# A change to a kernel

A Trainium2 kernel in raw Bass. Each change is traced through the code before it is run; then its result is given, and at the end why.

## The inputs

From the reference program:

~~~python
D_MODEL = 1024
BATCH = 1
SEQ = 512
DEPTH = 1
D_MIX = D_MODEL
D_S5 = D_MIX // 2
S5_GROUP = 16
N_S5_GROUPS = D_S5 // S5_GROUP
S5_STATE = 64
D_GDN = D_MIX - D_S5
GDN_HEAD_DIM = 128
N_GDN_HEADS = D_GDN // GDN_HEAD_DIM
CONV_WIDTH = 4
CHUNK = 64
D_IN = D_S5 + 4 * D_GDN + 2 * N_GDN_HEADS
N_EXPERT_GROUPS = 4
EXPERTS_PER_GROUP = 8
N_EXPERTS = N_EXPERT_GROUPS * EXPERTS_PER_GROUP
TOP_K_IN_GROUP = 2
D_EXPERT = D_MODEL // 4
N_MOD = 6
EPS = 1e-6
POOL_WIDTH = D_MODEL // 2
POOL_GROUPS = 4
POOL_GROUP_DIM = POOL_WIDTH // POOL_GROUPS
POOL_WINDOWS = (2, 4, 8, 16)
LRU_WIDTH = D_MODEL
LRU_HEADS = 16
LRU_HEAD_DIM = LRU_WIDTH // LRU_HEADS
RG_C = 8.0
IN_COLS = POOL_WIDTH + 2 * LRU_WIDTH + 2 * D_MODEL
N_GROUPS = 4
EXP_PER_GROUP = 4
N_EXP = N_GROUPS * EXP_PER_GROUP
TOP_K = 2
D_EXPERT_2 = D_MODEL // 2
_drawn_inputs = setup_inputs
def setup_inputs(seed=0):
    out = dict(first_inputs(seed))
    for name, value in second_inputs(seed + 1).items():
        if name != "x":
            out[name + "_2"] = value
    return out
def setup_inputs(seed=0):
    import zlib
    import numpy as np
    out = dict(_drawn_inputs(seed))
    spreads = {}
    factors = {'norm1_g': 4.548,
     'norm2_g': 3.514,
     'lam_re': 200.0,
     'lam_im': 3.611,
     'log_step': 3.437,
     's5_b_re': 6.56,
     's5_b_im': 21.31,
     's5_c_re': 4.607,
     's5_c_im': 21.588,
     'w_glu': 4.769,
     'b_glu': 55.818,
     'gdn_norm_g': 5.109,
     'norm1_g_2': 3.65,
     'pool_scale_2': 4.949,
     'conv_b_2': 2.999,
     'rg_b_r_2': 32.185,
     'rg_b_i_2': 8.0,
     'norm2_g_2': 2.743,
     'router_group_b_2': 5.149,
     'router_expert_b_2': 24.968,
     'norm_f_g_2': 22.9}
    for name, (base, spread) in spreads.items():
        noise = np.random.default_rng([zlib.crc32(name.encode()), seed]).standard_normal(out[name].shape)
        drawn = base * np.exp(spread * noise) if base else spread * noise
        out[name] = jnp.asarray(drawn.astype(out[name].dtype))
    for name, factor in factors.items():
        out[name] = (out[name] * factor).astype(out[name].dtype)
    return out
~~~

## The kernel

This version passes the check below. Parts that the changes do not touch are left out, as marked.

~~~python
from contextlib import ExitStack
import concourse.bass as bass
from concourse import mybir
F32 = mybir.dt.float32
I32 = mybir.dt.int32
U32 = mybir.dt.uint32
ALU = mybir.AluOpType
ACT = mybir.ActivationFunctionType
AX = mybir.AxisListType
P = 128
T = 512
NT = T // P
D = 1024
KD = D // P
HALF = 512
EPS = 1e-6
# ... lines 17 to 51 left out
class Experts:
    def __init__(self, tag, NE, NG, EG, HV, F, runs, slots, early, later, router, bias, gu, dn, gate, x_rows, y_rows,
# ... lines 54 to 67 left out
        rows = [tiles[4 * i:4 * i + 4] for i in range(self.NP)]
        self.units = [(x, v) for row in rows for x in dict.fromkeys(row) if x < F for v in range(HV)][0:NU]
        self.steps, self.last, self.ups, self.downs = [], [], [], []
        count = 0
        for row in rows:
# ... lines 73 to 76 left out
        for row in rows:
# ... lines 78 to 121 left out
        self.eng, self.sem, self.n = eng, sem, 0
# ... lines 123 to 126 left out
    def link(self, ins):
        self.eng.wait_ge(self.sem, self.mark(ins))
# ... lines 129 to 188 left out
def token_mixer(nc, m, d, s5, g):
    with ExitStack() as ctx:
        sem = lambda name: ctx.enter_context(nc.semaphore(f"s5_{name}"))
        buf = m.spare.rearrange("p (n t) -> p n t", n=4)
        by_time = lambda ap: ap.rearrange("p (j n) -> p n j", j=4)
        ps = m.mix_ps
# ... lines 195 to 197 left out
        to_rows, rows, bu, rotated, x_out, y_mm, gel, to_ch, ch = \
            (sem(n) for n in ("torows", "rows", "bu", "rot", "x", "ymm", "gel", "toch", "ch"))
# ... lines 200 to 240 left out
        orec, oroot, o_n, o_tr, fin = (sem(n) for n in ("orec", "oroot", "on", "otr", "fin"))
        b_rows, g_cols = m.big[0:NADA, 0:HALF], m.big[0:KD, 1536:1664]
        part = m.big[:, 2560:3584].rearrange("p (r n) -> p r n", r=2)
        fold = m.big[:, 3840:3968]
        bin_t = m.big[:, 3968:6016].rearrange("p (i r c) -> p i r c", i=NS5, r=2)
        eye2, by_row = m.big[:, 6016:6080], m.big[:, 6080:6096].rearrange("p (q r) -> p q r", r=4)
        shift, scale = m.big[:, 6096:6104], m.big[:, 6104:6112]
        squares_of_x = m.big[:, 7168:8192]
        x_n = m.big[:, 12288:14336].rearrange("p (r n) -> p r n", r=2)
        b_rep = m.spare.rearrange("p (i r c) -> p i r c", i=NS5, r=2)
        g_row, scale2 = m.mods[:, 2 * D:3 * D], m.mods[:, 4 * D:5 * D]
        late_rows = [m.mods[:, 4096:4608], m.mods[:, 3072:3584]]
        late_mods = [m.mods[:, 4096:6144], m.mods[:, 2048:4096]]
        late_bank = [ps[:, 7, :], ps[:, 6, :]]
        c_bc = m.mods[:, 3584:3840].rearrange("p (k n) -> p k n", k=KD)
        sc = m.mods[:, 4608:4928].rearrange("p (n i) -> p n i", n=20)
        c_act, skip = m.mods[:, 4928:4936], m.mods[:, 4936:4952]
        sel = m.mods[:, 4952:4960].rearrange("p (a b) -> p a b", a=2)
        ms, rstd = m.mods[:, 4960:4964], m.mods[:, 4964:4968]
        (STEP, XR, RHO1, TH, K, R, HS, SN, BRE, BIM, DEN, CR, CI, RHO, TURN, T3, T0, T1, T2, T4) = \
            (sc[:, n, :] for n in range(20))
        x_ps, tp = ps[:, 4:6, :], ps[:, 6:8, :]
        par, const, c_done, cb_done, fold_ready = sem("par"), sem("const"), sem("cact"), sem("cbc"), sem("fold")
        ev, pool_own, rows_ready, c_in = sem("ev"), sem("pool"), sem("rowsin"), sem("cin")
# ... lines 265 to 270 stand in the diff
        bias_in, g_in, mod_st, mods_in = m.late_sems
        mod_ev, scale2_r, rows_st, shift_in, gate_in = (sem(n) for n in ("modev", "scale2", "rowsst", "shin", "gatein"))
        of_pair = lambda ap: ap.rearrange("p (n h) -> p n h", h=G16)
        by_lag = lambda ap, lags: ap.rearrange("p i (k h) -> p i k h", k=lags)
        def product_of(eng, n):
            if n % 4 == 3:
                m.stream.wait_used(eng, IN0 + n // 4)
            else:
                eng.wait_ge(mm, n // 4 * 3 + n % 4 + 1)
        half_t = [slice(0, HALF // 2), slice(HALF // 2, HALF)]
        quarter = lambda ap: ap.rearrange("p (k n) -> p k n", k=4)
        first_slot, second_slot = (m.ring[:, (IN0 + n) % RING, :] for n in (1, 2))
        b_of = quarters(m.a_t)
        t1, t2, t4, s1 = (quarter(first_slot[:, n * D:(n + 1) * D]) for n in range(4))
        s2, s4 = (quarter(second_slot[:, n * D:(n + 1) * D]) for n in range(2))
        t3 = b_of[0, 1]
        v_rows = second_slot[:, 2 * D:4 * D].rearrange("p (n t) -> p n t", n=4)
        rows_at = {3: (v_rows[:, 0:2, :], v_rows[:, 2:4, :]), 4: (m.z_t[:, 0:2, :], m.z_t[:, 2:4, :])}
        both_p = lambda bank: ps[:, bank, :].rearrange("p (b t) -> p b t", b=2)
        def block_of(q, a, b):
            w = m.ring[:, (IN0 + q) % RING, :].rearrange("p (k n) -> p k n", k=KD)
            return w[:, 4 * b:4 * b + 4, 2 * a * P:2 * (a + 1) * P]
        def multiplied(eng, q, what):
            if what == "p4":
                m.stream.wait_used(eng, IN0 + q)
            else:
                eng.wait_ge(mm, 9 + 6 * (q - 3) + ("p1", "p2", "p5", "p6", "p3", "p7").index(what) + 1)
        def added_up(eng, q, what):
            eng.wait_ge(x_out, 8 + 7 * (q - 3) + ("c11", "u2", "u4", "c12", "u3", "c22", "c21").index(what) + 1)
        def moved_out(eng, q, what):
            eng.wait_ge(rows, 4 + ((3, "p1"), (4, "p1"), (4, "p5")).index((q, what)) + 1)
        def summed(eng, q, what):
            names = [(3, n) for n in ("t1", "s1", "t2", "s2", "s4", "t4", "s3", "t3")] + [(4, n) for n in ("s1", "s2", "s4", "s3")]
            eng.wait_ge(perm_own, 16 + names.index((q, what)) + 1)
        with nc.Block() as block:
            @block.sync
# ... lines 307 to 318 stand in the diff
                m.stream.load(sp, LATE[2], LATE[2] + 1)
                multiplied(sp, 4, "p3")
                sp.wait_ge(conv, 12)
                m.stream.load(sp, LATE[1], LATE[1] + 1)
                m.stream.wait_used(sp, IN0 + 4)
                sp.wait_ge(done, 10)
                m.stream.load(sp, LATE[0], LATE[0] + 1)
                m.stream.load(sp, LATE[3], LATE[7])
                m.stream.load(sp, OUT0, OUT0 + 2)
                m.stream.load(sp, LATE[7], LATE[7] + 1)
                sp.wait_ge(mod_ev, 2)
                for c in (2, 3, 0, 1):
                    sp.dma_start(d["mod_rows"][1:2, c * HALF:(c + 1) * HALF], late_rows[1][32 * c:32 * c + 1, :]).then_inc(rows_st, 16)
                sp.wait_ge(rows_st, 64)
                sp.wait_ge(scale2_r, 2)
                sp.dma_start(m.mods[:, 3 * D:4 * D], d["mod_rows"][1, D:2 * D].partition_broadcast(P)).then_inc(shift_in, 16)
                sp.dma_start(m.mods[:, 2 * D:3 * D], d["mod_rows"][1, 0:D].partition_broadcast(P)).then_inc(gate_in, 16)
                sp.wait_ge(finite, 32)
                sp.wait_ge(shift_in, 16)
                sp.wait_ge(gate_in, 16)
            @block.gpsimd
            def _(pool):
                st = Steps(pool, pool_own)
# ... lines 342 to 354 left out
                for r in range(4):
                    rows = slice(32 * r, 32 * r + 32)
                    for j in range(4):
                        to = s5.perm[rows, j, :].rearrange("p (g j h) -> p g j h", g=2, j=4)[:, :, j, :]
                        pool.tensor_copy(to, m.ident[rows, 32 * r:32 * r + 32].rearrange("p (g h) -> p g h", g=2))\
# ... lines 360 to 384 left out
                for n in range(8):
                    h, g = n // 4, 32 * (n % 4)
                    c = (8 - 4 * h + n % 4) * HALF
                    pool.dma_start(late_rows[h][g:g + 32, :], d["b_ada"][0, c:c + HALF].partition_broadcast(32)).then_inc(bias_in, 16)
                pool.dma_start(g_row, d["norm2_g"].partition_broadcast(P)).then_inc(g_in, 16)
# ... lines 390 to 426 left out
                pool.dma_start(late_mods[0], d["mod_rows"][0].partition_broadcast(P)).then_inc(mods_in, 16)
# ... lines 428 to 434 left out
            def _(dve):
# ... lines 436 to 482 left out
                st.link(dve.tensor_reduce(sel[:, 1, :], m.ident[:].rearrange("p (r c) -> p r c", r=4), AX.X, ALU.add))
                dve.wait_ge(par, 16)
                tt(by_row, over(at(m.par, "s5_d"), 4), rows_of(sel[:, 1, :], 4), ALU.mult).then_inc(skip_in, 1)
                dve.wait_ge(lam_a, 1)
                lre, lim = at(m.par, "lam_re"), at(m.par, "lam_im")
                st.link(tt(XR, lre, STEP, ALU.mult))
                st.link(tt(TH, lim, STEP, ALU.mult))
                st.link(ts(T0, TH, 1.0 / TWO_PI, None, ALU.mult))
                st.link(ts(K, T0, ROUND, -ROUND, ALU.add, ALU.add))
                st.link(tt(TURN, T0, K, ALU.subtract))
                dve.tensor_scalar(R, TURN, TWO_PI, None, ALU.mult).then_inc(lam_v, 1)
                st.link(ts(T0, XR, 1.0 / 256, None, ALU.mult))
                st.link(ts(T1, T0, 1.0 / 6, 1.0, ALU.mult, ALU.add))
                for div in (5.0, 4.0, 3.0, 2.0):
                    st.link(tt(T1, T1, T0, ALU.mult))
                    st.link(ts(T1, T1, 1.0 / div, 1.0, ALU.mult, ALU.add))
                st.link(tt(RHO1, T1, T0, ALU.mult))
                for _ in range(8):
                    st.link(stt(RHO1, RHO1, 2.0, RHO1, ALU.add, ALU.mult))
                st.link(ts(RHO, RHO1, 1.0, None, ALU.add))
                dve.wait_ge(lam_a, 2)
                st.link(tt(T0, HS, HS, ALU.mult))
                st.link(ts(T0, T0, -2.0, None, ALU.mult))
# ... lines 506 to 511 stand in the diff
                st.link(dve.reciprocal(DEN, DEN))
                st.link(tt(T0, BRE, lre, ALU.mult))
                st.link(tt(T1, BIM, lim, ALU.mult))
                st.link(tt(T0, T0, T1, ALU.add))
                st.link(tt(CR, T0, DEN, ALU.mult))
                st.link(tt(T0, BIM, lre, ALU.mult))
# ... lines 518 to 526 stand in the diff
                    st.link(tt(T1, pi(k - 1), pi(1), ALU.mult))
                    st.link(tt(pr(k), T0, T1, ALU.subtract))
                    st.link(tt(T0, pr(k - 1), pi(1), ALU.mult))
                    st.link(tt(T1, pi(k - 1), pr(1), ALU.mult))
                    st.link(tt(pi(k), T0, T1, ALU.add))
                st.link(ts(pr(1), BRE, 1.0, None, ALU.add))
                st.link(tt(pi(1), BIM, BIM, ALU.max))
                next_power(2)
                next_power(3)
                br, bi = of_pair(at(m.par, "b_re")), of_pair(at(m.par, "b_im"))
                bb = [bin_t[:, :, r, 48:64] for r in range(2)]
                tb = s5.x[:, 0, 0:256].rearrange("p (n h) -> p n h", h=G16)
                for r, (x, y, op) in enumerate(((br, bi, ALU.subtract), (bi, br, ALU.add))):
                    st.link(tt(bb[r], x, over(CR, G16), ALU.mult))
                    st.link(tt(tb, y, over(CI, G16), ALU.mult))
                    st.link(tt(bb[r], bb[r], tb, op))
                def times_power(to, re, im, k, minus):
                    st.link(tt(to(0), re, over(pr(k), G16), ALU.mult))
                    st.link(tt(tb, im, over(pi(k), G16), ALU.mult))
                    st.link(tt(to(0), to(0), tb, ALU.subtract))
                    st.link(tt(to(1), re, over(pi(k), G16), ALU.mult))
                    st.link(tt(tb, im, over(pr(k), G16), ALU.mult))
                    if minus:
# ... lines 550 to 557 left out
                dve.wait_ge(skip_ps, 1)
                dve.tensor_copy(skip[:], tp[:, 0, 0:NS5]).then_inc(skip_out, 1)
                for r in range(2):
                    st.link(dve.tensor_copy(by_lag(b_rep[:, :, r, :], 4), bb[r].unsqueeze(2).to_broadcast([P, NS5, 4, G16])))
                dve.wait_ge(folded, 2)
                st.link(dve.tensor_copy(shift, ps[:, 2, 0:8]))
                st.link(dve.tensor_copy(scale, ps[:, 2, 8:16]))
                dve.wait_ge(folded, 4)
                stt(scale, ps[:, 3, 0:8], 1.0, scale, ALU.add, ALU.mult).then_inc(scale_in, 1)
                dve.wait_ge(a_out, 2 * NT)
                dve.wait_ge(scale_in, 1)
                for k in range(KD):
                    dve.tensor_scalar(m.a_t[:, k, :], m.a_t[:, k, :], scale[:, k:k + 1], shift[:, k:k + 1], ALU.mult, ALU.add)\
                       .then_inc(a_done, 1)
                st.link(dve.tensor_reduce(s5.fold8[:], m.ident[:].rearrange("p (a e) -> p e a", a=4)[:, 0:8, :], AX.X, ALU.add))
                st.link(dve.memset(s5.w_pad[:], 0.0))
                dve.tensor_copy(s5.w_pad[:, :, 0:8], at(m.par, "w_gates").rearrange("p (k n) -> p k n", k=KD)).then_inc(padded, 1)
                cr, ci = of_pair(at(m.par, "c_re")), of_pair(at(m.par, "c_im"))
                c_lag = lambda k: (lambda r: s5.c_pow[:, :, r, G16 * k:G16 * (k + 1)])
                st.link(ts(s5.c_pow[:, :, 0, 0:G16], cr, 1.0, None, ALU.mult))
                st.link(ts(s5.c_pow[:, :, 1, 0:G16], ci, -1.0, None, ALU.mult))
                for k in (1, 2, 3):
                    st.link(times_power(c_lag(k), cr, ci, k, True))
# ... lines 581 to 586 stand in the diff
                st.link(ts(T0, TURN, 4.0, None, ALU.mult))
                st.link(ts(K, T0, ROUND, -ROUND, ALU.add, ALU.add))
                st.link(tt(s5.turn4[:], T0, K, ALU.subtract))
                st.link(tt(s5.cos, rows_of(m.t_row[:, 0:P], NS5), over(s5.turn4[:], P), ALU.mult))
                st.link(dve.tensor_scalar(s5.sin, s5.cos, ROUND, -ROUND, ALU.add, ALU.add))
                tt(s5.cos, s5.cos, s5.sin, ALU.subtract).then_inc(angle, 1)
                st.link(stt(T0, RHO1, 2.0, RHO1, ALU.add, ALU.mult))
                st.link(stt(T0, T0, 2.0, T0, ALU.add, ALU.mult))
                st.link(ts(s5.rho4[:], T0, 1.0, None, ALU.add))
                dve.wait_ge(ga, 2)
                st.link(stt(SP, AD, 0.0, SP, ALU.max, ALU.add))
                st.link(tt(v3(G), v3(SP), rows_of(EA[:, 0:NH], NT), ALU.mult))
                ts(G, G, -1.0, None, ALU.mult).then_inc(gv, 1)
                st.link(tt(eye2, m.ident[:, 0:CH], m.ident[:, CH:P], ALU.add))
                st.link(tt(s5.taps, over(skip[:], CH), rows_of(eye2, NS5), ALU.mult))
                dve.wait_ge(taps_ps, 2)
                lags = tp[:, 0:2, :].rearrange("p b (i c) -> p (b i) c", c=CH)
                for j in range(4):
                    o = s5.taps[:, :, G16 * j:CH]
                    end = stt(o, lags[:, :, 0:CH - G16 * j], sel[:, 0, j:j + 1], o, ALU.mult, ALU.add)
                    if j < 3:
                        st.link(end)
                end.then_inc(taps_r, 1)
# ... lines 610 to 665 left out
                def bounded(t):
                    rows = h4(ps[:, 4 + 3 * (t % 2), :])
# ... lines 668 to 670 left out
                    for s in half:
                        st.link(tt(h4(decay[s, t % 2, :]), rows[s, :, s], over(GC[s, 4 * t:4 * t + 4], CH), ALU.subtract))
# ... lines 673 to 709 left out
                def inverse_length(t):
                    c = slice(4 * t, 4 * t + 4)
                    dve.wait_ge(o_sq, 4 * t + 4 if t < NT - 1 else 4 * t + 2)
                    st.link(ts(NAB[:, c], AD[:, c], 1.0 / P, EPS, ALU.mult, ALU.add))
                    dve.reciprocal(NAB[:, c], NAB[:, c]).then_inc(orec, 1)
# ... lines 715 to 756 left out
                st.link(ts(length, ps[:, 4, :], EPS, None, ALU.add))
                dve.reciprocal(length, length).then_inc(rec, 1)
# ... lines 759 to 839 left out
            def _(act):
# ... lines 841 to 844 left out
                def rows_out(q):
                    act.wait_ge(to_rows, 4)
                    act.activation(m.u_t[:, q, :].rearrange("p (i n) -> p i n", i=4), to_row[:, :, q * P:(q + 1) * P], ACT.Copy)\
                       .then_inc(rows, 1)
# ... lines 849 to 870 left out
                    act.activation(channels(n, sq[:, n % 4, :]), channels(n), ACT.Square).then_inc(sqd, 1)
                def block_out(q, what):
                    bank, home, h = (0, 0, 1) if what == "p1" else (2, 1, 1)
                    multiplied(act, q, what)
                    act.activation(rows_at[q][home][:, :, half_t[h]], both_p(bank), ACT.Copy).then_inc(rows, 1)
                def decays(t):
                    act.wait_ge(diff, t + 1)
                    act.activation(decay[:, t % 2, :], decay[:, t % 2, :], ACT.Exp).then_inc(dec, 1)
                    if t >= 2:
                        act.wait_ge(qd, t - 1)
                    act.activation(eg[:, t % 2, :], ps[:, 4 + 3 * (t % 2), :], ACT.Exp).then_inc(egr, 1)
                def tokens_out(t):
                    act.wait_ge(vk, t + 1)
                    act.activation(v_tok[:, t, :], ps[:, 3, :], ACT.Copy).then_inc(vk_ev, 1)
                    act.activation(k_tok[:, t, :], ps[:, 7, :], ACT.Copy).then_inc(vk_ev, 1)
                    for h in range(NH):
                        n, c = slice(h * P, (h + 1) * P), 4 * t + h
                        act.activation(k_tail[:, t, n], ps[:, 7, n], ACT.Copy, scale=EKT[:, c:c + 1]).then_inc(vk_ev, 1)
                def values_out(t):
                    act.wait_ge(vals, t + 1)
                    b = 4 * min(t, 1)
                    act.activation(val_of(t), h4(ps[:, b, :]), ACT.Copy).then_inc(val_ev, 1)
                    act.activation(outer[:, :, t].rearrange("p h a c -> p a h c"),
# ... lines 894 to 905 stand in the diff
                act.wait_ge(const, 1)
                own.link(act.activation(s5.half_pi[:], m.ones[:, 0:1], ACT.Copy, scale=TWO_PI / 4))
                def bin_copy(b):
                    act.wait_ge(bin_turned, b + 1)
                    act.activation(s5.b_in[:, 4 * b:4 * b + 4, :, :].rearrange("p i r s -> p (i r s)"), tp[:, b % 2, :], ACT.Copy)\
                       .then_inc(bin_out, 1)
                def scaled_in(t):
                    if t >= 2:
                        act.wait_ge(turned, 2 * t - 2)
                    act.activation(x_n[:, t % 2, :], m.x[:, t, :], ACT.Copy, scale=rstd[:, t:t + 1]).then_inc(scaled, 1)
                def turned_out(t):
                    for h in range(2):
                        act.wait_ge(turned, 2 * t + h + 1)
                        act.activation(m.a_t[:, 4 * h:4 * h + 4, t * P:(t + 1) * P],
                                       x_ps[:, h, :].rearrange("p (k n) -> p k n", k=4), ACT.Copy).then_inc(a_out, 1)
                def part_out(n):
                    m.stream.wait_used(act, ADA0 + n)
# ... lines 923 to 947 stand in the diff
                act.activation(partial, ps[:, 3, :], ACT.Copy).then_inc(gp, 1)
                bin_copy(1)
                bin_copy(2)
                bin_copy(3)
                channels_out(0)
                act.wait_ge(gev, 1)
                act.activation(v3(BETA), gates[:, :, 4:8], ACT.Sigmoid).then_inc(ga, 1)
                act.wait_ge(gv, 1)
# ... lines 956 to 961 stand in the diff
                own.link(act.activation(s5.sin, s5.cos, ACT.Sin, scale=TWO_PI))
                own.link(act.activation(s5.cos, s5.cos, ACT.Abs))
                act.activation(s5.cos, s5.cos, ACT.Sin, scale=-TWO_PI, bias=s5.half_pi[:]).then_inc(waves, 1)
                channels_out(2)
                act.wait_ge(gcd, 1)
                act.activation(EGC, GC, ACT.Exp).then_inc(gd, 1)
                act.activation(EKT, DT, ACT.Exp).then_inc(gd, 1)
                act.activation(g.gl[:].rearrange("p a n -> p (a n)"), ps[:, 5, 96:128], ACT.Exp).then_inc(gd, 1)
                channels_out(3)
                for q in range(4):
                    rows_out(q)
                last_tap(0)
                last_tap(1)
                silu(0)
                last_tap(2)
                gelu(0)
                silu(1)
                last_tap(3)
                back_out(0)
                silu(2)
                last_tap(4)
                gelu(1)
                back_out(1)
# ... lines 985 to 1072 left out
            def _(pe):
# ... lines 1074 to 1155 left out
                def inputs(q):
                    pe.wait_ge(rows, 4)
# ... lines 1158 to 1370 left out
                def gain_columns():
                    pe.matmul(ps[:, 2, 8:16], g_cols, m.ident[0:KD, 0:KD], start=True, stop=True)
# ... lines 1373 to 1398 left out
                def turn(t):
                    pe.wait_ge(scaled, t + 1)
                    for h in range(2):
                        if t:
                            pe.wait_ge(a_out, 2 * t - 1 + h)
                        for k in range(4):
                            c = 4 * h + k
                            last = pe.transpose(x_ps[:, h, k * P:(k + 1) * P], x_n[:, t % 2, c * P:(c + 1) * P], m.ident[:])
                        last.then_inc(turned, 1)
# ... lines 1408 to 1421 left out
                                  start=False, stop=False)
                    if n == 3:
                        m.stream.wait(pe, ADA0 + 3)
                    for k in range(4, KD):
                        g = slice(32 * (k - 4), 32 * (k - 4) + 32)
                        last = pe.matmul(ps[g, n % 2, :], c_bc[:, k, :], w[:, k, :], start=False, stop=True)
                    m.stream.free(last, ADA0 + n)
                def late_part(i):
                    h, j = i // 4, i % 4
                    m.stream.wait(pe, LATE[i])
                    if i == 0:
                        pe.wait_ge(vk_ev, 24)
                    if i == 4:
                        pe.wait_ge(val_ev, 8)
                    w = m.ring[:, LATE[i] % RING, :].rearrange("p (c k n) -> p c k n", c=4, k=2)
                    for k in range(2):
                        for c in range(4):
                            o = slice(32 * c, 32 * c + 32)
                            last = pe.matmul(late_bank[h][o, :], c_bc[:, 2 * j + k, :], w[:, c, k, :],
                                             start=(j == 0 and k == 0), stop=(j == 3 and k == 1))
                    m.stream.free(last, LATE[i])
                def warm_up(n):
                    pe.wait_ge(const, 2)
# ... lines 1445 to 1453 stand in the diff
                        o = slice(32 * (k % 4), 32 * (k % 4) + 32)
                        last = pe.matmul(ps[o, 3, :], s5.w_pad[:, k, :], m.a_t[:, k, :], start=(k < 4), stop=(k >= 4))
                    last.then_inc(gm, 1)
                def gate_columns():
                    pe.wait_ge(gp, 1)
                    for t in range(NT):
                        last = pe.matmul(ps[:, 5, t * 8:t * 8 + 8], partial[:, t * P:(t + 1) * P], s5.fold8[:], start=True, stop=True)
# ... lines 1461 to 1480 stand in the diff
                columns_of(3)
                turn_bin(1)
                product(0)
                gate_sums()
                turn_bin(2)
                gate_columns()
                turn_bin(3)
                product(1)
                taps_of(0)
                taps_of(1)
                product(2)
                chunk_ends()
                product(3)
                turn_rows(0)
                turn_rows(1)
                turn_rows(2)
                turn_rows(3)
                product(4)
                inputs(0)
                product(5)
                inputs(1)
                product(6)
                outputs(0)
# ... lines 1504 to 1614 left out
def mix_and_route(nc, m, c, chunk0, gate, scale, shift, g_src, mixer, ctx, x):
    NE, NG, EG, F, NR, NP = c.NE, c.NG, c.EG, c.F, c.NR, c.NP
    NL, NS = NG + NE, NP + EXTRA
    sem = lambda name: ctx.enter_context(nc.semaphore(f"{c.tag}r_{name}"))
    sb = lambda name, shape, dt=F32: ctx.enter_context(nc.sbuf_tensor(f"{c.tag}r_{name}", shape, dt))
    ps = x.ps
    mm, sc, ev, kept, sq, inv, root = (sem(n) for n in ("mm", "sc", "ev", "kept", "sq", "inv", "root"))
    a_ready, tr, ev_a, ev_v, flat_lg, lg_out, logit, g_in = \
        (sem(n) for n in ("a", "tr", "eva", "evv", "lt", "lo", "lg", "gin"))
    rows_in = [sem(f"rows{t}") for t in range(NT)]
    late, rk_r = sem("late"), sem("rk")
    ready, both_r, count, small, spread, rank, hot, table, own, ex_r, wide_r, order_ps = \
        (sem(n) for n in ("ready", "both", "cnt", "small", "spread", "rank", "hot", "tab", "own", "ex", "wide", "ord"))
# ... lines 1628 to 1637 left out
    ms = sb("ms", [P, NT])
# ... lines 1639 to 1684 left out
    def sync(sp):
        if g_src is not None:
            sp.dma_start(scale, g_src.partition_broadcast(P)).then_inc(g_in, 16)
# ... lines 1688 to 1713 left out
    def tensor(pe):
# ... lines 1715 to 1765 left out
        def keep_clock(bank, *widths):
            for n in widths:
# ... lines 1768 to 1836 left out
    def scalar(act):
        def root_of(t):
            act.wait_ge(inv, t + 1)
            act.activation(ms[:, t:t + 1], ms[:, t:t + 1], ACT.Sqrt).then_inc(root, 1)
# ... lines 1841 to 1844 left out
        for t in range(NT):
            act.wait_ge(ev, 2 * t + 2)
            act.activation(a[t], m.x[:, t, :], ACT.Square, accum_out=m.ss[:, t:t + 1]).then_inc(sq, 1)
# ... lines 1848 to 1871 left out
    def vector(dve):
        st = Steps(dve, own)
        tt, ts, stt, red = dve.tensor_tensor, dve.tensor_scalar, dve.scalar_tensor_tensor, dve.tensor_reduce
# ... lines 1875 to 1886 left out
        def normed(t):
            dve.wait_ge(sq, t + 1)
            r = ms[:, t:t + 1]
            st.link(ts(r, m.ss[:, t:t + 1], 1.0 / D, EPS, ALU.mult, ALU.add))
            dve.reciprocal(r, r).then_inc(inv, 1)
# ... lines 1892 to 1907 left out
        def top_two(t):
# ... lines 1909 to 1911 left out
            st.link(stt(l, ps[:, 5, t * NL:(t + 1) * NL], of(ms), crow, ALU.mult, ALU.add))
# ... lines 1913 to 2027 left out
        st = Steps(dve, own_t)
        ts, stt = dve.tensor_scalar, dve.scalar_tensor_tensor
# ... lines 2030 to 2043 left out
def experts(nc, m, c, tail_of, ctx, x):
    HV, NP, NJ = c.HV, c.NP, len(c.steps)
    sem = lambda name: ctx.enter_context(nc.semaphore(f"{c.tag}x_{name}"))
    sb = lambda name, shape, dt=F32: ctx.enter_context(nc.sbuf_tensor(f"{c.tag}x_{name}", shape, dt))
# ... lines 2048 to 2051 left out
    hs, h, ht, ps, tr, xa, xd = x.hs, x.h, x.ht, x.ps, x.tr, x.xa, x.xd
    ovf, in_x = sb("ovf", [1, 1 + EXTRA]), sb("in_x", [1, 2, c.NE])
    sl, hr, htr, hte, ya, yd, own, listed, complete = \
        (sem(n) for n in ("sl", "hr", "htr", "hte", "ya", "yd", "own", "lst", "complete"))
# ... lines 2056 to 2118 left out
    def tensor(pe):
        def turn(i):
            pe.wait_ge(c.got[i % 2], 16 * ((i + 1) // 2))
            pe.wait_ge(xa, i)
            pe.wait_ge(xd, i)
            for k in range(KD):
                last = pe.transpose(ps[:, k // 4, (k % 4) * P:(k % 4 + 1) * P], xg[:, i % 2, k * P:(k + 1) * P], m.ident[:])
            last.then_inc(tr, 1)
# ... lines 2127 to 2163 left out
        for j in range(NJ):
            if j == 0:
                turn_h(0)
                if HV == 1:
                    down(0)
                    turn(1)
                continue
            up(j)
            if j % HV == HV - 1 and j + 1 < NJ:
                turn(j // HV + 1)
# ... lines 2174 to 2188 left out
    def scalar(act):
        def x_in(i):
# ... lines 2191 to 2206 left out
        for j in range(NJ):
# ... lines 2208 to 2210 left out
            if j % HV == HV - 1 and j + 1 < NJ:
                x_in(j // HV + 1)
# ... lines 2213 to 2224 left out
    def vector(dve):
        st = Steps(dve, own)
        tt, ts, stt, red = dve.tensor_tensor, dve.tensor_scalar, dve.scalar_tensor_tensor, dve.tensor_reduce
        (PSUM_, E2, R) = (c.one[:, n, :] for n in (2, 7, 8))
        INC, DOFF, iot = c.ends[:, 0, :], c.ends[:, 1, :], c.iot
        def late(j):
            if j == 0:
# ... lines 2232 to 2235 left out
                st.link(dve.reciprocal(c.wt[:, :, 0], R))
# ... lines 2237 to 2258 left out
        def x_in(i):
# ... lines 2260 to 2276 left out
        for j in range(NJ):
# ... lines 2278 to 2280 left out
            if j % HV == HV - 1 and j + 1 < NJ:
                x_in(j // HV + 1)
# ... lines 2283 to 2296 left out
def overflow(nc, m, c, x, ctx):
    sem = lambda name: ctx.enter_context(nc.semaphore(f"{c.tag}o_{name}"))
    sb = lambda name, shape, dt=F32: ctx.enter_context(nc.sbuf_tensor(f"{c.tag}o_{name}", shape, dt))
    HV, NP, NJ = c.HV, c.NP, len(c.steps)
    wg = m.units[:, 3, 0:SLOT].rearrange("p (k n) -> p k n", k=KD)
    wd = m.units[:, 3, SLOT:UNIT].rearrange("p (k n) -> p k n", k=2)
    xg, ysb, xt, hs, h, ht, ps = m.units[:, 2, 0:D], m.units[:, 2, D:2 * D], x.xt, x.hs, x.h, x.ht, x.ps
# ... lines 2304 to 2307 left out
        (sem(n) for n in ("clean", "wr", "wr2", "idx", "tr", "xe", "up", "sl", "hr", "htr", "hte", "dn", "ye"))
# ... lines 2309 to 2311 left out
    def tiles(eng, body, before, behind=None):
# ... lines 2313 to 2320 left out
    def sync(sp):
# ... lines 2322 to 2337 left out
        def behind():
            rows = c.y_rows.rearrange("(k t p) n -> t p k n", k=2, t=NT)
            sp.wait_ge(x.complete, 1)
            for t in range(NT):
                if t >= 2:
                    sp.wait_ge(again_done, t - 1)
                sp.dma_start(again[:, t % 2], rows[t]).then_inc(again_in[t % 2], 16)
# ... lines 2345 to 2448 left out
def load_rows(sp, c, y):
    rows = c.y_rows.rearrange("(k t p) n -> t p k n", k=2, t=NT)
    c.scattered(sp)
    for t in range(NT):
        sp.dma_start(y[t], rows[t]).then_inc(c.back[t], 16)
# ... lines 2454 to 2487 left out
def combine_and_store(nc, m, c, x, ctx, d):
    sem = lambda name: ctx.enter_context(nc.semaphore(f"{c.tag}c_{name}"))
# ... lines 2490 to 2492 left out
    ss = ctx.enter_context(nc.sbuf_tensor(f"{c.tag}c_ss", [P, NT, 2], F32))
    ms = ctx.enter_context(nc.sbuf_tensor(f"{c.tag}c_ms", [P, NT], F32))
    g_in, done, own, sq, inv, root, scaled, fin_a, fin_v, stored, most, last = \
        (sem(n) for n in ("g", "done", "own", "sq", "inv", "root", "z", "fina", "finv", "stored", "most", "last"))
    halves = [slice(0, HALF), slice(HALF, D)]
    def early(sp):
        sp.dma_start(g_row, d["normf_g2"].partition_broadcast(P)).then_inc(g_in, 16)
# ... lines 2500 to 2513 left out
    def scalar(act):
        for t in range(NT):
            for q in range(2):
# ... lines 2517 to 2519 left out
                act.activation(junk[:, halves[q]], m.x[:, t, halves[q]], ACT.Square, accum_out=ss[:, t, q:q + 1]).then_inc(sq, 1)
            act.wait_ge(inv, t + 1)
            act.activation(ms[:, t:t + 1], ms[:, t:t + 1], ACT.Sqrt).then_inc(root, 1)
            act.wait_ge(scaled, 2 * t + 1)
            act.wait_ge(root, t + 1)
            act.activation(y[t][:, 1, halves[0]], y[t][:, 0, halves[0]], ACT.Copy, scale=ms[:, t:t + 1]).then_inc(fin_a, 1)
# ... lines 2526 to 2531 left out
    def vector(dve):
        st = chain
        stt, ts, tt = dve.scalar_tensor_tensor, dve.tensor_scalar, dve.tensor_tensor
# ... lines 2535 to 2539 left out
        def norm(t):
            r = ms[:, t:t + 1]
            dve.wait_ge(sq, 2 * t + 1)
            st.link(ts(r, ss[:, t, 0:1], 1.0 / D, EPS, ALU.mult, ALU.add))
            dve.wait_ge(sq, 2 * t + 2)
            st.link(stt(r, ss[:, t, 1:2], 1.0 / D, r, ALU.mult, ALU.add))
            dve.reciprocal(r, r).then_inc(inv, 1)
        def finish(t):
            dve.wait_ge(scaled, 2 * t + 2)
            dve.wait_ge(root, t + 1)
            ts(y[t][:, 1, halves[1]], y[t][:, 0, halves[1]], ms[:, t:t + 1], None, ALU.mult).then_inc(fin_v, 1)
# ... lines 2551 to 2580 left out
def combine_and_project(nc, m, c, x, ctx, d, s):
    N = NIN2 * 4
    sem = lambda name: ctx.enter_context(nc.semaphore(f"p2_{name}"))
    sb = lambda name, shape: ctx.enter_context(nc.sbuf_tensor(f"p2_{name}", shape, F32))
    pz, ps = x.ps[:, 0:4, :], x.ps[:, 4:8, :]
# ... lines 2586 to 2591 left out
    ss, ms, spare = sb("ss", [P, 2, 4]), sb("ms", [P, 2, 4]), sb("spare", [P, 1])
    most, last_in = sem("most"), sem("lastin")
    g_in, added, scaled, sq_x, sq_z, inv, root, a_ready, tr, ev, fin = \
        (sem(n) for n in ("g", "add", "z", "sqx", "sqz", "inv", "root", "a", "tr", "ev", "fin"))
# ... lines 2596 to 2601 left out
        (sem(n) for n in ("own", "pown", "sums", "conv", "gmm", "ra", "aa", "sq", "mur", "muq", "pin", "pmm",
                          "pev", "ca", "cv", "cnt", "xd"))
# ... lines 2604 to 2659 left out
    def early(sp):
        sp.dma_start(g_row[:, 0, :], d["normf_g"].partition_broadcast(P)).then_inc(g_in, 16)
        sp.dma_start(g_row[:, 1, :], d["norm1_g2"].partition_broadcast(P)).then_inc(g_in, 16)
        load_rows(sp, c, y)
    def sync(sp):
# ... lines 2665 to 2668 left out
        sp.dma_start(m.big[:, 12288:13312], d["heads"]).then_inc(m.heads_in, 16)
        sp.dma_start(m.big[:, 13312:13824], d["pool_w"]).then_inc(m.heads_in, 16)
# ... lines 2671 to 2677 left out
    def tensor(pe):
        def turn(t):
            pe.wait_ge(a_ready, t + 1)
            for k in range(KD):
                last = pe.transpose(x.ps[:, 2 * t + k // 4, (k % 4) * P:(k % 4 + 1) * P], y[t][:, 1, k * P:(k + 1) * P], m.ident[:])
            last.then_inc(tr, 1)
# ... lines 2684 to 2692 left out
        def gates_of(q):
# ... lines 2694 to 2696 left out
            for k in range(2):
                for h in range(2):
                    rows, to = head[h], head[h if k == 0 else 1 - h]
                    last = pe.matmul(ps[to, 2 * (q % 2) + k, :], s.heads[rows, k, q, :], xc[rows, q % 2, :], start=True, stop=True)
# ... lines 2701 to 2759 left out
        turn(0)
        turn(1)
# ... lines 2762 to 2766 left out
        turn(2)
        turn(3)
        product(3, slice(0, HALF // 2))
        pe.wait_ge(ev, 8)
        pe.wait_ge(m.heads_in, 32)
# ... lines 2772 to 2782 left out
    def scalar(act):
        st = Steps(act, sq)
        def squares_x(t):
# ... lines 2786 to 2788 left out
            act.activation(junk, m.x[:, t, :], ACT.Square, accum_out=ss[:, t // 2, t % 2:t % 2 + 1]).then_inc(sq_x, 1)
        def squares_z(t):
            act.wait_ge(scaled, t + 1)
            act.wait_ge(sq_x, t + 1)
            act.activation(junk, y[t][:, 0, :], ACT.Square, accum_out=ss[:, t // 2, 2 + t % 2:3 + t % 2]).then_inc(sq_z, 1)
        def roots(p):
            act.wait_ge(inv, p + 1)
            act.activation(ms[:, p, :], ms[:, p, :], ACT.Sqrt).then_inc(root, 1)
# ... lines 2797 to 2801 left out
        def first_norm(t):
            act.wait_ge(root, t // 2 + 1)
            act.activation(m.x[:, t, :], y[t][:, 0, :], ACT.Copy, scale=ms[:, t // 2, t % 2:t % 2 + 1]).then_inc(fin, 1)
# ... lines 2805 to 2882 left out
        st = Steps(pool, pown)
# ... lines 2884 to 2947 left out
    def vector(dve):
        st = Steps(dve, own)
        tt, ts, stt = dve.tensor_tensor, dve.tensor_scalar, dve.scalar_tensor_tensor
# ... lines 2951 to 2955 left out
        def lengths(p):
            u, v = ms[:, p, 0:2], ms[:, p, 2:4]
            dve.wait_ge(sq_x, 2 * p + 2)
            dve.wait_ge(sq_z, 2 * p + 2)
            st.link(ts(u, ss[:, p, 0:2], 1.0 / D, EPS, ALU.mult, ALU.add))
            st.link(ts(v, ss[:, p, 2:4], 1.0 / D, None, ALU.mult))
            st.link(stt(v, u, EPS, v, ALU.mult, ALU.add))
            dve.reciprocal(ms[:, p, :], ms[:, p, :]).then_inc(inv, 1)
        def second_norm(t):
            dve.wait_ge(root, t // 2 + 1)
            stt(y[t][:, 1, :], y[t][:, 0, :], ms[:, t // 2, 2 + t % 2:3 + t % 2], g_row[:, 1, :], ALU.mult, ALU.mult).then_inc(a_ready, 1)
# ... lines 2967 to 3015 left out
        dve.reciprocal(m.big[:, 13824:13888], m.big[:, 13824:13888]).then_inc(ca, 1)
# ... lines 3017 to 3028 left out
        for q in range(1, NIN2):
# ... lines 3030 to 3033 left out
            (c11, c12), (c21, c22) = ([rows[:, :, h] for h in half_t] for rows in rows_at[q])
# ... lines 3035 to 3069 left out
class Merge:
    def __init__(self, m, c, s, sem, ps, a0, a1):
        self.m, self.s, self.ps = m, s, ps
# ... lines 3073 to 3185 left out
    def vector(self, dve):
        st = Steps(dve, self.own)
# ... lines 3188 to 3197 left out
        def gated(w, u, r, n):
            rows = self.sums[w, u][r][:, :, n]
            st.link(tt(rows, rows, self.gates[w][2 * u + r][:, :, n], ALU.mult))
            if w == "b":
                tt(rows, rows, self.sums["a", u][r][:, :, n], ALU.add).then_inc(self.done, 1)
# ... lines 3203 to 3245 left out
        sem = lambda name: ctx.enter_context(nc.semaphore(f"{c.tag}_{name}"))
# ... lines 3247 to 3253 left out
        x.ps = m.mix_ps if gate is not None else ctx.enter_context(nc.psum_tensor(f"{c.tag}_ps", [P, 8, HALF], F32))
# ... lines 3255 to 3281 left out
def program(nc, d):
    with ExitStack() as ctx:
        sb = lambda name, shape, dt=F32: ctx.enter_context(nc.sbuf_tensor(name, shape, dt))
        sem = lambda name: ctx.enter_context(nc.semaphore(name))
        m = Shared()
        d["x_rows"] = nc.dram_tensor("x_rows", (T, D), F32, kind="Internal").ap()
        d["x_rows2"] = nc.dram_tensor("x_rows2", (T, D), F32, kind="Internal").ap()
        d["y_rows"] = nc.dram_tensor("y_rows", (2 * T, D), F32, kind="Internal").ap()
        d["mod_rows"] = nc.dram_tensor("mod_rows", (2, 2 * D), F32, kind="Internal").ap()
        m.x = sb("x", [P, NT, D])
        m.ss = sb("ss", [P, NT])
        m.mods = sb("mods", [P, 6 * D])
        m.store = sb("store", [P, STORE])
        m.ring = m.store[:, 0:RING * SLOT].rearrange("p (s n) -> p s n", s=RING)
        m.units = m.store[:].rearrange("p (s n) -> p s n", s=NU - 1)
        m.big = m.store[:, RING * SLOT:STORE]
        m.par = sb("par", [P, NCOL])
        m.rows = sb("rows", [P, NROW])
        m.ident, m.ones, m.tri = sb("ident", [P, P]), sb("ones", [P, P]), sb("tri", [P, P])
        masks = sb("masks", [P, D])
        m.upto, m.same = masks[:, 0:P], masks[:, P:2 * P]
        m.level = masks[:, 2 * P:8 * P].rearrange("p (n k) -> p n k", n=6)
        m.gate2 = masks[:]
        m.t_row = sb("t_row", [P, T])
# ... lines 3306 to 3312 stand in the diff
        with nc.semaphore("first_of_phases") as first:
            m.phase_sems = range(first.num, LAST_SEM)
            m.expert_sems = range(sems["gu_ready"][0].num, LAST_SEM)
        late = [d["w_ada"][c:c + 4, :, 2 * k * HALF:(2 * k + 2) * HALF].rearrange("c p n -> p c n")
                for c in (8, 4) for k in range(4)]
        src = [d["w_ada"][n] for n in range(NADA)] + [d["w_in"][n] for n in range(NIN)] + late[0:4] + [d["w_glu"]] + late[4:8]
        src += [d["w_out"][n] for n in range(2)]
        src += [d["w_in2"][n] for n in range(NIN2)] + [d["proj_a"]] + [d["proj_b"][n] for n in range(2)]
        src += [d["w_out2"][n] for n in range(2)]
        assert len(src) == NCHUNK
        m.stream = Stream(m, src)
        m.spare = m.mods[:, 0:2 * D]
        mod = lambda n: m.mods[:, n * D:(n + 1) * D]
        r = lambda k: 5 + k
        runs1 = [(4, 2), (3, 2), (2, 3), (r(16), 1), (1, 3), (r(17), 1), (0, 3), (r(18), 1), (r(21), 1), (r(22), 1), (r(23), 1), (r(24), 1)]
        runs1 += [(r(9), 2), (r(10), 2), (r(11), 2), (r(12), 2), (r(7), 2), (r(0), 4), (r(8), 2), (r(13), 2), (r(14), 2), (r(2), 4)]
        runs1 += [(r(19), 1), (r(20), 1), (r(15), 2), (r(5), 2), (r(1), 4), (r(6), 2), (r(26), 1), (r(4), 3), (r(25), 1), (r(3), 3)]
        q = lambda k: 3 + k
        runs2 = [(2, 4), (0, 3), (q(7), 2), (1, 3), (q(0), 4), (q(2), 3), (q(8), 2), (q(3), 3), (q(1), 4), (q(4), 3), (q(9), 2)]
        runs2 += [(q(5), 3), (q(10), 2), (q(11), 2), (q(6), 3), (q(12), 1)]
        first_three = [(n, "all") for n in range(3)]
        m1 = Experts(tag="m1", homes=(1, 4), in_turn=False, KEPT=2, NE=32, NG=4, EG=8, HV=1, F=5, runs=runs1, slots=(0, 3, 4, 2, 1, 5), early=first_three + [(3, "down"), (4, "down")],
                     later=[(3, "up"), (4, "up")], router="w_router", bias=None,
                     gu=d["gu"], dn=d["dn"], gate=m.gate2, x_rows=d["x_rows"], y_rows=d["y_rows"], **gathers[0], **sems)
        m2 = Experts(tag="m2", homes=(0, 4), in_turn=True, KEPT=2, NE=16, NG=4, EG=4, HV=2, F=3, runs=runs2, slots=(2, 3, 4, 0, 1, 5), early=first_three + [(4, "up")],
                     later=[(3, "all"), (4, "down")], router="w_router2",
                     bias=row_at(m.rows, "router_b2"), gu=d["gu2"], dn=d["dn2"], gate=None,
# ... lines 3340 to 3373 left out
def _layouts(i):
# ... lines 3375 to 3401 left out
    return dict(
        x=f(i["x"][0].reshape(NT, P, D).transpose(1, 0, 2)),
        cols=f(np.concatenate([cols[n].reshape(P, k) for n, k in COLS], 1)),
        rows=f(np.concatenate([i["a_log"][0], i["dt_bias"][0], i["router_group_b_2"][0], i["router_expert_b_2"][0]])),
        b_ada=f(i["b_ada"]), norm1_g=f(i["norm1_g"][0]), norm2_g=f(i["norm2_g"][0]), normf_g=f(i["normf_g"]),
# ... lines 3407 to 3426 left out
~~~

## The check

Each version is built for the chip and then run in the instruction-level simulator with its race detector on. The run must end, and the outputs must be finite and agree with the reference within bounds. A version can fail by a data race, a semaphore race, a deadlock, NaN or inf, wrong values, a read of memory that it has not written, or a refusal by the build. The simulator fills memory that was never written with NaN and refuses most reads of bytes that still belong to an earlier tile.

## Change 1, to the kernel above

~~~diff
--- before.py
+++ after.py
@@ -265,6 +265,7 @@
         lam_a, lam_v = sem("lama"), sem("lamv")
         folded, squared, inverse, rooted, scaled, scale_in, turned, a_out, a_done = \
             (sem(f"n1_{n}") for n in ("folded", "sq", "inv", "root", "scaled", "scale", "tr", "out", "done"))
+        x_half = [sem(f"x_half{h}") for h in range(2)]
         ada_half, in_half, masks_r = sem("ada_half"), sem("in_half"), sem("masks_r")
         skip_in, skip_ps, skip_out, bin_in, bin_turned, bin_out, taps_in, taps_ps, taps_r, perm_own, padded = \
             (sem(n) for n in ("skipin", "skip", "skipout", "bin", "bturn", "bout", "tin", "tps", "tapsr", "perm", "pad"))
@@ -307,12 +308,14 @@
             def _(sp):
                 sp.dma_start(m.par[:, 0:KD], d["cols"][:, 0:KD]).then_inc(c_in, 16)
                 sp.dma_start(m.par[:, KD:], d["cols"][:, KD:]).then_inc(par, 16)
-                sp.dma_start(m.x[:], d["x"]).then_inc(m.x_in, 16)
+                for h in range(2):
+                    sp.dma_start(m.x[:, 2 * h:2 * h + 2, :], d["x"][:, 2 * h:2 * h + 2, :]).then_inc(x_half[h], 16)
                 m.stream.load(sp, ADA0, ADA0 + 3)
                 m.stream.load_halves(sp, ADA0 + 3, ada_half)
                 m.stream.load_halves(sp, IN0, in_half)
                 m.stream.load(sp, IN0 + 1, IN0 + RING)
-                sp.wait_ge(m.x_in, 16)
+                for h in range(2):
+                    sp.wait_ge(x_half[h], 16)
                 for k in range(2):
                     sp.dma_start(d["y_rows"][k * T:(k + 1) * T].rearrange("(t p) n -> p t n", p=P), m.x[:]).then_inc(finite, 16)
                 m.stream.load(sp, IN0 + RING, LATE[0])
@@ -506,6 +509,9 @@
                 st.link(stt(T1, T0, 1.0, RHO1, ALU.add, ALU.mult))
                 st.link(tt(BRE, T1, T0, ALU.add))
                 st.link(tt(BIM, RHO, SN, ALU.mult))
+                dve.wait_ge(squared, NT)
+                st.link(ts(ms[:], m.ss[:], 1.0 / D, EPS, ALU.mult, ALU.add))
+                dve.reciprocal(ms[:], ms[:]).then_inc(inverse, 1)
                 st.link(tt(T0, lre, lre, ALU.mult))
                 st.link(tt(T1, lim, lim, ALU.mult))
                 st.link(tt(DEN, T0, T1, ALU.add))
@@ -518,9 +524,6 @@
                 st.link(tt(T1, BRE, lim, ALU.mult))
                 st.link(tt(T0, T0, T1, ALU.subtract))
                 st.link(tt(CI, T0, DEN, ALU.mult))
-                dve.wait_ge(squared, NT)
-                st.link(ts(ms[:], m.ss[:], 1.0 / D, EPS, ALU.mult, ALU.add))
-                dve.reciprocal(ms[:], ms[:]).then_inc(inverse, 1)
                 pr, pi = (lambda k: s5.power[:, 0, k - 1, :]), (lambda k: s5.power[:, 1, k - 1, :])
                 def next_power(k):
                     st.link(tt(T0, pr(k - 1), pr(1), ALU.mult))
@@ -581,6 +584,7 @@
                 dve.wait_ge(gf, 1)
                 dve.tensor_copy(m.gates[:], ps[:, 5, 0:NT * 8]).then_inc(gev, 1)
                 dve.wait_ge(gev, 1)
+                dve.wait_ge(rows_ready, 48)
                 tt(v3(AD), gates[:, :, 0:4], rows_of(row_at(m.rows, "dt_bias"), NT), ALU.add).then_inc(gv, 1)
                 next_power(4)
                 times_power(c_lag(4), cr, ci, 4, True).then_inc(taps_in, 1)
@@ -894,12 +898,11 @@
                                    ps[:, b + 1:b + 3, 0:256].rearrange("p a (h c) -> p a h c", h=NH), ACT.Copy).then_inc(val_ev, 1)
                 own = Steps(act, act_own)
                 act.dma_start(b_rows, d["b_ada"].rearrange("o (n c) -> (o n) c", c=HALF)[0:NADA]).then_inc(rows_ready, 16)
-                act.dma_start(m.rows[:], d["rows"].partition_broadcast(P)).then_inc(rows_ready, 16)
-                act.dma_start(g_cols, d["norm1_g"].rearrange("(k n) -> k n", n=P)).then_inc(rows_ready, 16)
                 act.wait_ge(c_in, 16)
                 act.activation(c_act[:], at(m.par, "c"), ACT.Silu).then_inc(c_done, 1)
                 act.wait_ge(par, 16)
                 act.activation(STEP, at(m.par, "log_step"), ACT.Exp).then_inc(lam_a, 1)
+                act.dma_start(g_cols, d["norm1_g"].rearrange("(k n) -> k n", n=P)).then_inc(rows_ready, 16)
                 act.wait_ge(lam_v, 1)
                 own.link(act.activation(HS, R, ACT.Sin, scale=0.5))
                 act.activation(SN, R, ACT.Sin).then_inc(lam_a, 1)
@@ -923,25 +926,25 @@
                     if n >= 2:
                         act.wait_ge(folded, n - 1)
                     act.activation(part[:, n % 2, :], ps[:, n % 2, :], ACT.Copy).then_inc(ev, 1)
-                act.wait_ge(m.x_in, 16)
                 for t in range(NT):
+                    act.wait_ge(x_half[t // 2], 16)
                     if t:
                         act.wait_ge(squared, t)
                     act.activation(squares_of_x, m.x[:, t, :], ACT.Square, accum_out=m.ss[:, t:t + 1]).then_inc(squared, 1)
                 act.wait_ge(inverse, 1)
                 act.activation(rstd[:], ms[:], ACT.Sqrt).then_inc(rooted, 1)
-                part_out(0)
                 act.wait_ge(rooted, 1)
                 scaled_in(0)
                 scaled_in(1)
                 turned_out(0)
+                part_out(0)
                 scaled_in(2)
-                part_out(1)
                 turned_out(1)
                 scaled_in(3)
                 turned_out(2)
+                part_out(1)
+                turned_out(3)
                 part_out(2)
-                turned_out(3)
                 part_out(3)
                 bin_copy(0)
                 act.wait_ge(gm, 1)
@@ -956,6 +959,7 @@
                 own.link(act.activation(NAB, AD, ACT.Abs))
                 own.link(act.activation(NAB, NAB, ACT.Exp, scale=-1.0))
                 own.link(act.activation(SP, NAB, ACT.Ln, bias=1.0))
+                act.wait_ge(rows_ready, 48)
                 act.activation(EA[:, 0:NH], row_at(m.rows, "a_log"), ACT.Exp).then_inc(ga, 1)
                 channels_out(1)
                 act.wait_ge(angle, 1)
@@ -1445,9 +1449,6 @@
                     pe.wait_ge(par, 16)
                     for _ in range(n):
                         pe.matmul(ps[:, 2, :], m.ident[:], m.par[:, KD:KD + HALF], start=True, stop=True)
-                def unread(*widths):
-                    for n in widths:
-                        pe.matmul(ps[:, 2, 0:n], m.ident[:], m.x[:, 0, 0:n], start=True, stop=True)
                 def gate_sums():
                     pe.wait_ge(padded, 1)
                     for k in range(KD):
@@ -1461,20 +1462,19 @@
                     last.then_inc(gf, 1)
                 warm_up(7)
                 pe.wait_ge(cb_done, KD)
-                pe.wait_ge(rows_ready, 48)
+                pe.wait_ge(rows_ready, 32)
                 pe.wait_ge(fold_ready, 4)
                 skip_rows()
+                turn(0)
                 modulation(0)
-                warm_up(1)
                 gain_columns()
+                turn(1)
                 columns_of(0)
-                turn(0)
+                turn(2)
                 modulation(1)
-                turn(1)
+                turn(3)
                 columns_of(1)
-                turn(2)
                 modulation(2)
-                turn(3)
                 columns_of(2)
                 modulation(3)
                 turn_bin(0)
@@ -3306,7 +3306,7 @@
         m.route_cols = sb("route_cols", [P, 2, KD])
         m.w_ready = [sem(f"w_ready{n}") for n in range(RING)]
         m.w_free = [sem(f"w_free{n}") for n in range(RING)]
-        m.x_in, m.heads_in = sem("x_in"), sem("heads_in")
+        m.heads_in = sem("heads_in")
         m.late_sems = [sem(n) for n in ("bias_in", "g2_in", "mods_out", "mods_in")]
         gathers = [gather_semaphores(sem, tag) for tag in ("m1", "m2")]
         sems = expert_semaphores(sem)
~~~

### Trace

Step 1. The diff, hunk by hunk.
- Semaphores: `x_half` (two) is created in the mixer.
- sync: the one load of `m.x` becomes two loads, tiles 0-1 and 2-3, on `x_half[0]` and `x_half[1]`. The wait before the `y_rows` stores follows.
- vector: the wait on `squared`, the `ms` scaling and the reciprocal move up, from after CI to after BIM.
- vector: `dve.wait_ge(rows_ready, 48)` is added before the read of `dt_bias`.
- scalar: the loads of `m.rows` and `g_cols` leave the head of the queue. The `g_cols` load returns after STEP.
- scalar: squares wait per half, and `part_out` and `turned_out` are reordered.
- scalar: `act.wait_ge(rows_ready, 48)` is added before the read of `a_log`.
- tensor: `unread` is deleted.
- tensor: the wait on `rows_ready` drops from 48 to 32, one `warm_up(1)` goes, and `turn` and `modulation` are interleaved differently.
- program: `m.x_in` is removed.

Step 2. The split load of `m.x`. Half h covers tiles 2h and 2h+1 over 128 partitions. The scalar loop waits `x_half[t // 2]`: t=0 and 1 use half 0, t=2 and 3 use half 1. Each semaphore receives one +16 and each wait is for 16. The Trainium skill on DMA says that only the full 16 means all data has landed, and warns against two in-flight DMAs sharing one semaphore; here each half has its own. sync waits for both halves before it reads all of `m.x`. `turn` reads `x_n`, which the scalar engine writes after its own waits. `unread`, which read `m.x` directly, has no call among the printed lines. This place holds.

Step 3. Does any printed line still use `m.x_in`? The three printed uses (the load, the sync wait, the scalar wait) are all replaced. Left-out lines could hold another, but nothing printed suggests one.

Step 4. The early reciprocal on the vector queue. It waits `squared >= 4`. The scalar engine reaches its squares after `lam_a` 2, whose inputs come from `lam_v`, incremented by the vector engine before BRE. The vector engine waited `lam_a` 2 before HS was used, so no cycle arises there. The scalar engine then waits `inverse`, which this reciprocal provides. `m.ss` is complete at `squared` 4. The two chained writes to `ms` are linked by `st.link`. No fault here.

Step 5. The new interleaving of tensor and scalar. PE order: turn(0), modulation(0), gain_columns, turn(1), columns_of(0), turn(2), modulation(1), turn(3), columns_of(1).
- turn(0) needs `scaled` 1, given by `scaled_in(0)`.
- `turned_out(0)` follows turn(0); `part_out(0)` needs modulation(0), which PE issues next.
- turn(1) needs `a_out` 1 and 2, given by `turned_out(0)`, and `scaled` 2.
- `scaled_in(2)` needs `turned` 2; `turned_out(1)` needs `turned` 3 and 4 from turn(1).
- columns_of(0) has its part from `part_out(0)`, already ahead on the scalar queue. Its body is left out.
- turn(2) needs `scaled` 3 and `a_out` 3 and 4.
- `scaled_in(3)` needs `turned` 4; `turned_out(2)` needs turn(2), giving `a_out` 6.
- `part_out(1)` needs modulation(1), which stands before turn(3) on PE. `turned_out(3)` needs turn(3), which needs `a_out` 5 and 6 and `scaled` 4.
- `part_out(2)` needs `folded` 1 and modulation(2). Both lie ahead of it.
The printed order is free of cycles. `turn` uses banks 4-5, the parts banks 0-1 and the columns 2-3.

Step 6. The semaphore `rows_ready`. In the earlier kernel three DMAs each gave 16: `b_rows`, `m.rows` and `g_cols`, and PE waited 48 for all three. In the new text the scalar queue has `b_rows` (+16) and, after STEP, `g_cols` (+16). Sum: 32. PE's wait for 32 matches exactly these two, so PE proceeds safely; `modulation` and `gain_columns` have their rows.

Step 7. Who issues the third +16, the load of `m.rows`? The hunk at 894 deletes `act.dma_start(m.rows[:], d["rows"].partition_broadcast(P)).then_inc(rows_ready, 16)`, and only the `g_cols` line carries a `+` afterwards. No other hunk adds a load of `m.rows`: the sync hunk adds only the two `m.x` loads, and the later scalar hunks add waits and reorder calls. The left-out lines are unchanged code. Could one of them already give another 16? The old PE wait of 48 equals exactly the three printed increments, so a further increment is unlikely: it would have made 64, and unless it was ordered behind that wait or behind those loads, a wait for 48 could not have meant those three loads. Line offsets between hunks also add up: +4 before the 894 hunk, -1 in it, and +3 at the hunk at 956, so no added line is hidden between them.

Step 8. Consequence. `rows_ready` ends at 32. The vector engine reaches `dve.wait_ge(rows_ready, 48)` after `gev` and stops there. The `AD` sum behind it never runs, so `gv` gets no increment. The scalar engine waits `act.wait_ge(gv, 1)` after the Sigmoid and stops as well; its own wait for 48 lies further on and could not be met either. `next_power(4)`, `taps_in` and every later vector instruction stay blocked, so the tensor engine's tap products starve too.

Step 9. Would the missing data be read first? The printed reads of `m.rows`, `dt_bias` and `a_log`, stand behind the two waits for 48, so the unwritten `m.rows` is not reached before the stall.

Step 10. Weighing. The split of `x`, the moved reciprocal and the reordering appear sound. The dropped load of `m.rows` leaves two waits at 48 against a total of 32, on every schedule. The forecast is a hang, with the vector engine stuck before the `dt_bias` addition.

Verdict before the run: it deadlocks (chance of passing: 4 in 100).

### Result

The version deadlocked.

~~~text
DeadlockException: Deadlock detected!
simulate(): machine quiescent with 22 timeline(s) still parked — deadlock:
  core 0 I-1276: parked on SemWait { wait: SyncWait { sync_type: semaphore, id: 172, ant_name: Some("s5_gv"), wait_mode: sem_ge_imm, wait_value: Some(1), wait_reg: None }, receive_overhead_ns: 8 }
  core 0 I-1847: parked on SemWait { wait: SyncWait { sync_type: semaphore, id: 247, ant_name: Some("s5_tin"), wait_mode: sem_ge_imm, wait_value: Some(1), wait_reg: None }, receive_overhead_ns: 12 }
  core 0 I-231: parked on SemWait { wait: SyncWait { sync_type: semaphore, id: 159, ant_name: Some("s5_x"), wait_mode: sem_ge_imm, wait_value: Some(6), wait_reg: None }, receive_overhead_ns: 8 }
  core 0 I-527: parked on SemWait { wait: SyncWait { sync_type: semaphore, id: 223, ant_name: Some("s5_rowsin"), wait_mode: sem_ge_imm, wait_value: Some(48), wait_reg: None }, receive_overhead_ns: 7 }
[cut]
~~~

## Trying a fix

Step 7 found it: the deleted `m.rows` load leaves `s5_rowsin` at 32. I-527 waits for 48; I-1276 then starves on `s5_gv` 1, as in step 8. The list is cut. The load must return, ordered after PE's wait for 32; behind `turned_out(0)` it is.

~~~diff
--- before.py
+++ after.py
@@ -938,4 +938,5 @@
                 scaled_in(1)
                 turned_out(0)
+                act.dma_start(m.rows[:], d["rows"].partition_broadcast(P)).then_inc(rows_ready, 16)
                 part_out(0)
                 scaled_in(2)
~~~

The total is 48 again, and the load is issued before the scalar queue can block on `gv`. `turned_out(0)` waits for `turned`, which PE raises only after its wait for 32, so the third increment cannot stand in for `b_rows` or `g_cols`. Both readers of `m.rows` wait for 48. The risks left are a left-out early reader and a fault that the stall hid, likely in the reordered banks. Chance of passing: 86 in 100.

The patched version passed the check.

The pass confirms the count of 48 and the placement behind `turned_out(0)`; the patched version was not run on a chip. The patch cures the fault and gives up no part of the change. "Both readers of `m.rows`" is too narrow: `bias=row_at(m.rows, "router_b2")` is a third printed use, with no printed wait of its own on `rows_ready`. "The load must return, ordered after PE's wait for 32" is too strict: the third increment is also safe when it is ordered after the two increments that this wait counts, and a load on a semaphore of its own would not meet this wait at all. No hunk was tested alone.

## Why change 1 failed

A wait for at least N is met only when increments that add up to N or more arrive, and none of those it needs may itself depend on passing the wait. Before the change, three loads at the head of the scalar queue gave the tensor engine its count, and the reads of `dt_bias` and `a_log` came behind that engine's work through `gf` and `gv`.

A chip would hang too, since the count cannot reach 48 there either; not run.

The trace in hindsight. Step 7 decided it, and step 8 followed it to the stall; both hold. Recounted: the waits in `turn` for `a_out` are 1 and 2, 3 and 4, 5 and 6, and the hunk offsets are +4, then +3, as stated. Step 5's banks for the columns, and the increments of `folded`, rest on left-out bodies. Step 7's exclusion of a hidden increment was an inference from the earlier wait of 48; the vector queue's stall bears it out. Step 9 names only the reads of `dt_bias` and `a_log` and leaves out the use of `router_b2`; what it says of those two reads holds. The pass of the patched version shows that the new interleaving and the split load of `m.x` meet no fault in the simulator.

To carry over. When a change moves DMA loads that share one counting semaphore, add up the increments that remain and compare them with every wait on it, those the change adds included. A deleted load needs a matching added one, or waits that no longer count it; where its data are still read, something else has to bring them, with the readers ordered behind it.
